# A change to a kernel

A Trainium2 kernel in Tile. Each change is traced through the code before it is run; then its result is given, and at the end why.

## The inputs

From the reference program:

~~~python
D_MODEL = 1024
BATCH = 1
SEQ = 128
DEPTH = 2
DEC_BATCH = 1
DEC_SEQ = 256
PAST_LEN = 128
GRID_W = 64
HEAD_DIM = 64
BRANCH_W = D_MODEL // 2
GLA_HEADS = 4
GLA_DV = BRANCH_W // GLA_HEADS
GLA_DK = GLA_DV // 2
GLA_LOWRANK = 16
GLA_TAU = 16.0
GLA_CHUNK = 32
SWA_Q_HEADS = BRANCH_W // HEAD_DIM
SWA_KV_HEADS = 2
SWA_GROUP = SWA_Q_HEADS // SWA_KV_HEADS
SWA_WINDOW = 128
SWA_BLOCK = 128
NA_HEADS = BRANCH_W // HEAD_DIM
NA_ROWS = 8
NA_COLS = 16
MLP_HIDDEN = 4 * D_MODEL
ROPE_BASE = 10000.0
EPS = 1e-6
Q_BLOCK = 128
SPLIT_SIZES = (
    GLA_HEADS * GLA_DK, GLA_HEADS * GLA_DK, GLA_HEADS * GLA_DV, GLA_HEADS * GLA_DV,
    GLA_LOWRANK, GLA_LOWRANK,
    SWA_Q_HEADS * HEAD_DIM, SWA_KV_HEADS * HEAD_DIM, SWA_KV_HEADS * HEAD_DIM,
    NA_HEADS * HEAD_DIM, NA_HEADS * HEAD_DIM, NA_HEADS * HEAD_DIM,
    D_MODEL, D_MODEL, D_MODEL,
)
IN_W = sum(SPLIT_SIZES)
kernel_name = "hybrid_prefix_diffusion_trunk_step"
~~~

The reference program's inputs, by name, type and shape:

~~~text
x_prompt: float32 [1, 128, 1024]
x_sample: float32 [1, 256, 1024]
state_gla: float32 [1, 2, 2, 4, 64, 128]
cache_swa_k: float32 [1, 2, 128, 2, 64]
cache_swa_v: float32 [1, 2, 128, 2, 64]
cache_na_k: float32 [1, 2, 128, 8, 64]
cache_na_v: float32 [1, 2, 128, 8, 64]
c: float32 [1, 1024]
c_ctx: float32 [1024]
w_mod: float32 [2, 1024, 6144]
b_mod: float32 [2, 6144]
norm1: float32 [2, 1024]
norm2: float32 [2, 1024]
w_in: float32 [2, 1024, 6944]
w_a2_f: float32 [2, 16, 256]
b_a_f: float32 [2, 256]
w_a2_b: float32 [2, 16, 256]
b_a_b: float32 [2, 256]
gla_onorm: float32 [2, 128]
qn_swa: float32 [2, 64]
kn_swa: float32 [2, 64]
sink_swa: float32 [2, 8]
qn_na: float32 [2, 64]
kn_na: float32 [2, 64]
rpb_na: float32 [2, 8, 15, 31]
w_pa: float32 [2, 512, 1024]
w_pb: float32 [2, 512, 1024]
w_pc: float32 [2, 512, 1024]
w_o: float32 [2, 1024, 1024]
w_fc1: float32 [2, 1024, 4096]
w_fc2: float32 [2, 4096, 1024]
~~~

## The kernel

This version passes the check below. Parts that the changes do not touch are left out, as marked.

~~~python
from contextlib import ExitStack
import numpy as np
import concourse.bass as bass
import concourse.tile as tile
from concourse import mybir
from concourse._compat import with_exitstack
F32 = mybir.dt.float32
F32R = mybir.dt.float32r
U8 = mybir.dt.uint8
I32 = mybir.dt.int32
AF = mybir.ActivationFunctionType
ALU = mybir.AluOpType
AX = mybir.AxisListType
D = 1024
KT = 8
T = 384
DEPTH = 2
HID = 4096
EPS = 1e-6
BIG = 1.0e30
LEVELS = (64, 32, 16, 8, 4, 2, 1)
OFF = dict(aq=0, ak=256, av=512, ar=1024, al=1536, bq=1568, bk=2080, bv=2208, cq=2336, ck=2848, cv=3360)
GOFF = dict(a=3872, b=4896, c=5920)
CONDS = ((0, slice(0, 128)), (1, slice(128, 384)))
_PAR = [("c", 16)]
# ... lines 26 to 28 left out
PAR = {}
# ... lines 30 to 33 left out
NPAR = _o
@with_exitstack
def trunk_kernel(ctx: ExitStack, tc: tile.TileContext, A: dict):
    nc = tc.nc
    PSUM = bass.MemoryType.PSUM
    pers = ctx.enter_context(tc.tile_pool(name="pers", bufs=1))
    wpool = ctx.enter_context(tc.tile_pool(name="wpool", bufs=3))
    small = ctx.enter_context(tc.tile_pool(name="small", bufs=4))
    npool = ctx.enter_context(tc.tile_pool(name="npool", bufs=1))
    pmm = ctx.enter_context(tc.tile_pool(name="pmm", bufs=4, space=PSUM))
    pbx = ctx.enter_context(tc.tile_pool(name="pbx", bufs=3, space=PSUM))
    pmd = ctx.enter_context(tc.tile_pool(name="pmd", bufs=1, space=PSUM))
    dram = ctx.enter_context(tc.tile_pool(name="dram", bufs=1, space=bass.MemoryType.DRAM))
    def act(out, in_, func=AF.Copy, **kw):
        nc.scalar.activation(out=out, in_=in_, func=func, **kw)
    def tt(out, a, b, op):
        nc.vector.tensor_tensor(out=out, in0=a, in1=b, op=op)
    def stt(out, a, s, b, op0, op1):
        nc.vector.scalar_tensor_tensor(out=out, in0=a, scalar=s, in1=b, op0=op0, op1=op1)
    def ts(out, a, s1, op0, s2=None, op1=None):
        if op1 is None:
            nc.vector.tensor_scalar(out, a, s1, None, op0=op0)
        else:
            nc.vector.tensor_scalar(out, a, s1, s2, op0=op0, op1=op1)
    def mm(out, lhsT, rhs, start=True, stop=True):
        nc.tensor.matmul(out, lhsT, rhs, start=start, stop=stop)
    def mid(ap, n):
        p, m = ap.shape
        return ap.rearrange("p (o m) -> p o m", o=1).to_broadcast([p, n, m])
    def last(ap, n):
        p, m = ap.shape
        return ap.rearrange("p (m o) -> p m o", o=1).to_broadcast([p, m, n])
    def load(name, shape, dt=F32):
        t = pers.tile(shape, dt, name=name)
        nc.sync.dma_start(out=t, in_=A[name])
        return t
    par = load("par", [128, NPAR])
    ident = load("ident", [128, 128])
    def P(n):
        return par[:, PAR[n]]
    xt = {}
    def alloc_x(ct):
        return pers.tile([128, T], F32, tag=f"x{ct}", name=f"x{ct}")
    xdram = dram.tile([D, T], F32, name="xdram")
    def load_x(ct, src):
        xt[ct] = alloc_x(ct)
        nc.sync.dma_start(out=xt[ct], in_=src[ct * 128:(ct + 1) * 128, :])
    for ct in range(KT):
        load_x(ct, A["x"])
    ones = pers.tile([128, 256], F32, name="ones")
    nc.vector.memset(ones, 1.0)
    sT = pers.tile([128, KT, 32], F32, name="sT")
    nc.gpsimd.memset(sT, 0.0)
    th = small.tile([128, 16], F32, tag="s16", name="th")
# ... lines 88 to 90 left out
    consts = {}
    def late_consts():
        consts["swam"] = load("swam", [128, 2, T])
        for name, shape in (("lvl", [128, len(LEVELS) * 128]), ("colok", [128, 64])):
            r = wpool.tile([128, 1024], F32, tag="raw", name="mraw", bufs=NRAW)[:, :shape[1]]
            nc.sync.dma_start(out=r, in_=A[name])
            consts[name] = pers.tile(shape, U8, name=name)
# ... lines 98 to 101 left out
        for i in range(2):
            t_ = pers.tile([128, 640], F32, name=f"tb{i}")
# ... lines 104 to 106 left out
    def rstd(ss, n, inv):
        xe = small.tile([128, 16], F32, tag="rx", name="rx")[:, :n]
        y = small.tile([128, 16], F32, tag="ry", name="ry")[:, :n]
        t = small.tile([128, 16], F32, tag="rt", name="rt")[:, :n]
        ts(xe, ss, inv, ALU.mult, EPS, ALU.add)
        ts(y.bitcast(I32), xe.bitcast(I32), -0.5, ALU.mult, 1597463007.0, ALU.add)
        ts(xe, xe, -0.5, ALU.mult)
        for _ in range(3):
            tt(t, y, y, ALU.mult)
            tt(t, t, xe, ALU.mult)
            stt(y, t, 1.5, y, ALU.add, ALU.mult)
        return y
    class Unit:
        alloc = None
        pre = None
        def __init__(self, srcs, comp, split=True, needs=()):
            self.srcs, self.comp, self.split, self.needs = srcs, comp, split, needs
        def load(self):
            if self.alloc:
                self.raw = self.alloc()
            else:
                self.raw = wpool.tile([128, 1024], F32, tag="raw", name="raw", bufs=NRAW)
            for dst, src in self.srcs:
                nc.sync.dma_start(out=dst(self.raw), in_=src)
        def cut(self):
            if not self.split:
                return
            self.hi = wpool.tile([128, 1024], F32R, tag="whi", name="whi", bufs=NHI)
            self.lo = wpool.tile([128, 1024], F32R, tag="wlo", name="wlo", bufs=NHI)
            n = self.n
            act(self.hi[:, :n], self.raw[:, :n])
            tt(self.lo[:, :n], self.raw[:, :n], self.hi[:, :n], ALU.subtract)
    units = []
    def add_unit(srcs, comp, n=1024, split=True, needs=()):
        u = Unit(srcs, comp, split, needs)
        u.n = n
        units.append(u)
    modcol = [pers.tile([128, 48, 2], F32, name=f"modcol{l}") for l in range(DEPTH)]
    a1 = [pers.tile([128, KT, 2], F32, name=f"a1_{l}") for l in range(DEPTH)]
    a2 = [pers.tile([128, KT, 2], F32, name=f"a2_{l}") for l in range(DEPTH)]
    g1 = [pers.tile([128, KT, 2], F32, name=f"g1_{l}") for l in range(DEPTH)]
    mdst = {}
    def mod_cols(l, acc, n, pt, dst, bias):
        for i in range(n):
            nc.tensor.transpose(pt[:, i, :], acc[:, i * 128:(i + 1) * 128], ident)
        v = pt.rearrange("p n (j r) -> p n r j", j=4)[:, :, 0:2, :]
        nc.vector.tensor_reduce(out=dst, in_=v, axis=AX.X, op=ALU.add)
        tt(dst, dst, last(bias, 2), ALU.add)
    def mod_units(l, cc, acc_alloc, raw_alloc=None):
        w = A["w_mod"][l].rearrange("(k p) n -> p k n", p=128)
        out = []
        for u in range(4):
            def comp(un, u=u):
                if u == 0:
                    mdst["ps"] = pmd.tile([128, 512], F32, tag="md", name="md")
# ... lines 162 to 166 left out
                if u == 3:
                    acc = acc_alloc()
                    act(acc, ps)
                    pc = pbx.tile([128, 4, 128], F32, tag="bx", name="pc")
# ... lines 171 to 183 left out
    def mod_first(kt, raws, acc_alloc):
        w = A["w_mod"][0].rearrange("(k p) n -> p k n", p=128)
        class U:
            needs, n, pre = (), 0, None
            def load(self):
                self.raw = []
                for s_ in range(2):
                    r = raws(s_)
                    nc.sync.dma_start(out=r, in_=w[:, :, s_ * D + kt * 128:s_ * D + kt * 128 + 128])
                    self.raw.append(r)
            def cut(self):
                pass
            def comp(self, _):
                ps = pmd.tile([128, 4, 128], F32, tag="md", name="md")
                for s_ in range(2):
                    for k in range(KT):
                        j = k % 4
                        mm(ps[32 * j:32 * j + 32, s_, :], sT[:, k, :], self.raw[s_][:, k, :], k < 4, k >= 4)
                acc = acc_alloc()[:, 0:256]
                act(acc, ps[:, 0:2, :].rearrange("p s n -> p (s n)"))
                m = modcol[0][:, 0:16, :].rearrange("p (s k) c -> p k s c", s=2)[:, kt]
                mod_cols(0, acc, 2, ps[:, 2:4, :], m, P("bm0")[:, 0:16].rearrange("p (s k) -> p k s", s=2)[:, kt])
                stt(a1[0][:, kt, :], m[:, 1, :], 1.0, P("n10")[:, kt:kt + 1].to_broadcast([128, 2]), ALU.add, ALU.mult)
        return U()
    nst = {}
    def norm_acc(ct):
        sq = npool.tile([128, T], F32, tag="nsq", name="nsq", bufs=2)
        act(sq, xt[ct], AF.Square)
        if ct == 0:
            nst["acc"] = npool.tile([128, T], F32, tag="nacc", name="nacc", bufs=1)
# ... lines 214 to 216 left out
        if ct < KT - 2:
            return
        src = nst["acc"] if ct == KT - 2 else sq
        ps = pbx.tile([128, 4], F32, tag="bx", name="nss")
        for t in range(3):
            mm(ps[:, t:t + 1], src[:, t * 128:(t + 1) * 128], ones[:, 0:1])
        if ct == KT - 2:
            nst["ss"] = small.tile([128, 4], F32, tag="nss", name="nsum", bufs=1)
            ts(nst["ss"][:, 0:3], ps[:, 0:3], 1.0 / D, ALU.mult, EPS, ALU.add)
        else:
            nst["ps"] = ps
    hs = {}
    def norm_head():
        n = small.tile([128, 16], F32, tag="nch", name="nch", bufs=1)
# ... lines 231 to 234 left out
        for _ in range(3):
            for c in range(3):
                c1 = slice(c, c + 1)
                stt(t[:, c1], y[:, c1], xh[:, c1], y[:, c1], ALU.mult, ALU.mult)
            stt(y, t, 1.5, y, ALU.add, ALU.mult)
        pr = pbx.tile([128, T], F32, tag="bx", name="nrs")
        for c in range(3):
            mm(pr[:, c * 128:(c + 1) * 128], y[:, c:c + 1].to_broadcast([128, 128]), ident)
        rs = npool.tile([128, T], F32, tag="nacc", name="nrb", bufs=1)
        act(rs, pr)
        nst["pr"], nst["rs"] = pr, rs
        hs["hh"] = pers.tile([128, KT, T], F32R, tag="hh", name="hh")
        hs["hl"] = pers.tile([128, KT, T], F32R, tag="hl", name="hl")
    def norm_kt(kt, sc, sh, halloc):
        hh, hl = hs["hh"][:, kt, :], hs["hl"][:, kt, :]
        u = npool.tile([128, T], F32, tag="nsq", name="nu", bufs=2)
        tt(u, xt[kt], nst["pr"] if kt == 0 else nst["rs"], ALU.mult)
        h = halloc()
        for c, s_ in CONDS:
            act(hh[:, s_], u[:, s_], AF.Identity, scale=sc[:, kt, c:c + 1], bias=sh[:, kt, c:c + 1])
            ts(h[:, s_], u[:, s_], sc[:, kt, c:c + 1], ALU.mult, sh[:, kt, c:c + 1], ALU.add)
        tt(hl, h, hh, ALU.subtract)
    tasks = []
    done = set()
    def spawn(name, gen):
        tasks.append((name, gen))
    def step(width=2):
        for name, gen in tasks[:width]:
            try:
                with tc.high_priority(offset=HP):
                    next(gen)
            except StopIteration:
                tasks.remove((name, gen))
                done.add(name)
    def drain(names):
        n = 0
        while not all(x in done for x in names):
            step()
            n += 1
            assert n < 100000
    def run(us, rate, la_load=4, la_cut=2):
        n = len(us)
        for i in range(-la_load, n):
            if i + la_load < n:
                us[i + la_load].load()
            if 0 <= i + la_cut < n and i + la_cut >= 0:
                us[i + la_cut].cut()
            if i >= 0:
                u = us[i]
                if u.needs:
                    drain(u.needs)
                if u.pre:
                    u.pre()
                u.comp(u)
                for _ in range(rate(i) if callable(rate) else rate):
                    step()
    def feat_units(w, c0, nk, xin, evac, first_needs=(), nc_=2):
        out = []
        stt_ = {}
        kk = 8 // nc_
        nu = nk // kk
        wid = 128 * nc_
        for u in range(nu):
            def comp(un, u=u):
                hh, hl = xin()
                for c in range(nc_):
                    if u == 0:
                        stt_[c] = pmm.tile([128, T], F32, tag="mm", name="mmf")
                    ps = stt_[c]
                    for i in range(kk):
                        kt = kk * u + i
                        a = i * wid + c * 128
                        wh, wl = un.hi[:, a:a + 128], un.lo[:, a:a + 128]
                        mm(ps, wh, hh(kt), kt == 0, False)
                        mm(ps, wh, hl(kt), False, False)
                        mm(ps, wl, hh(kt), False, kt == nk - 1)
                    if u == nu - 1:
                        evac(c, ps)
            src = w[u * kk * 128:(u + 1) * kk * 128, c0:c0 + wid].rearrange("(k p) n -> p k n", p=128)
            un = Unit([(lambda r: r.rearrange("p (k n) -> p k n", k=kk), src)], comp,
                      needs=first_needs if u == 0 else ())
            un.n = 1024
            out.append(un)
        return out
    def tok_units(l, pieces, evac):
# ... lines 320 to 323 left out
        for u in range(4):
            def comp(un, u=u):
                for t in range(3):
                    if u == 0:
                        stt_[t] = pmm.tile([128, 512], F32, tag="mm", name="mmt")
# ... lines 329 to 349 left out
    def h_in():
        hh, hl = hs["hh"], hs["hl"]
        return (lambda k: hh[:, k, :]), (lambda k: hl[:, k, :])
    def x_update(l, ct, ps, gate):
        for c, s in CONDS:
            stt(xt[ct][:, s], ps[:, s], gate[:, ct, c:c + 1], xt[ct][:, s], ALU.mult, ALU.add)
    def mixer(l, mp):
        M = {}
        us = []
        def mt(shape, tag, bufs, name, dt=F32):
            return mp.tile(shape, dt, tag=tag, name=name, bufs=bufs)
        def t2(name, n=512):
            return mt([128, 512], "t2", 4, name)[:, :n]
        def t3(name):
            return mt([128, 770], "t3", 6, name)
        def w25(name):
            return mt([128, 640], "w25", 4, name)
        def bx(shape, name):
            return pbx.tile(shape, F32, tag="bx", name=name)
# ... lines 369 to 382 left out
        def new_oT(m):
            M["oTh" + m] = mt([128, 4, T], "oTh", 2, "oTh", F32R)
            M["oTl" + m] = mt([128, 4, T], "oTl", 2, "oTl", F32R)
        def prep():
            kctx = t2("kctx", 128)
            nc.sync.dma_start(out=kctx, in_=A["cache_swa_k"][0, l].rearrange("t h d -> t (h d)"))
            nc.sync.dma_start(out=M["vB"][:, 3, :], in_=A["cache_swa_v"][0, l].rearrange("t h d -> t (h d)"))
            kc2 = t2("kc2")
            nc.sync.dma_start(out=kc2, in_=A["cache_na_k"][0, l].rearrange("t h d -> t (h d)"))
            nc.sync.dma_start(out=M["vC"][:, 3, :], in_=A["cache_na_v"][0, l].rearrange("t h d -> t (h d)"))
            rope = consts["rope"]
            tq = M["tq"]
            ts(M["gq"], P(f"qs{l}"), 0.125, ALU.mult)
            ts(M["gc"], P(f"qc{l}"), 0.125, ALU.mult)
            ts(M["on"], P(f"on{l}"), 0.5, ALU.mult)
            for i, (g, s) in enumerate(((P(f"qs{l}"), 0.125), (P(f"ks{l}"), 1.0))):
                gv = g.rearrange("p (a h e) -> p a h e", a=2, h=2)
                for t in range(2):
                    stt(tq[:, 2 * i, t, :], rope[:, 0, t, :], s, g, ALU.mult, ALU.mult)
                    sv = rope[:, 1, t, :].rearrange("p (a h e) -> p a h e", a=2, h=2)
                    ov = tq[:, 2 * i + 1, t, :].rearrange("p (a h e) -> p a h e", a=2, h=2)
                    for h in range(2):
                        stt(ov[:, :, h, :], sv[:, :, h, :], s, gv[:, :, 1 - h, :], ALU.mult, ALU.mult)
            yield
            ps = bx([128, 128], "pk")
            nc.tensor.transpose(ps, kctx, ident)
            act(M["kTB"][:, 384:512], ps)
            ps = bx([128, 4, 128], "pk")
            for j in range(4):
                nc.tensor.transpose(ps[:, j, :], kc2[:, j * 128:(j + 1) * 128], ident)
            act(M["kTC"][:, :, 128:256], ps)
            nc.vector.tensor_copy(M["kTC"][:, :, 512:640], M["kTC"][:, :, 128:256])
            yield
        def b_norm(t):
            a = qk[t]
            sq = t3("sq")[:, :640]
            act(sq, a, AF.Square)
            ss = small.tile([128, 16], F32, tag="ss", name="ss")
            nc.vector.tensor_reduce(out=ss[:, 0:10], in_=sq.rearrange("p (h d) -> p h d", d=64), axis=AX.X, op=ALU.add)
            yield
            y = rstd(ss[:, 0:10], 10, 1.0 / 64)
            a3 = a.rearrange("p (h d) -> p h d", d=64)
            tt(a3, a3, last(y, 64), ALU.mult)
            yield
            if t == 0:
                o = t3("bo")[:, :640]
                tt(o[:, :512].rearrange("p (j t d) -> p t j d", j=4, t=2), a[:, :512].rearrange("p (t j d) -> p t j d", t=2, j=4),
                   M["gq"].rearrange("p (o q d) -> p o q d", o=1, q=1).to_broadcast([128, 2, 4, 64]), ALU.mult)
                tt(o[:, 512:].rearrange("p (h d) -> p h d", d=64), a3[:, 8:10, :], mid(P(f"ks{l}"), 2), ALU.mult)
                nc.gpsimd.dma_start(out=A["o_swa_k"][l], in_=o[:, 512:])
                a = o
            else:
                o1, o2 = t3("o1")[:, :640], t3("o2")[:, :640]
                for i, (c0, nh) in enumerate(((0, 8), (512, 2))):
                    av = a[:, c0:c0 + nh * 64]
                    tC, tS = M["tq"][:, 2 * i, t - 1, :], M["tq"][:, 2 * i + 1, t - 1, :]
                    tt(o1[:, c0:c0 + nh * 64].rearrange("p (h d) -> p h d", d=64), av.rearrange("p (h d) -> p h d", d=64),
                       mid(tC, nh), ALU.mult)
                    a5 = av.rearrange("p (n a h e) -> p n a h e", a=2, h=2, e=16)
                    o5 = o2[:, c0:c0 + nh * 64].rearrange("p (n a h e) -> p n a h e", a=2, h=2, e=16)
                    s4 = tS.rearrange("p (o a h e) -> p o a h e", o=1, a=2, h=2)
                    for h in range(2):
                        tt(o5[:, :, :, h, :], a5[:, :, :, 1 - h, :], s4[:, :, :, h, :].to_broadcast([128, nh, 2, 16]), ALU.mult)
                v = "p (t j d) -> p t j d"
                tt(a[:, :512].rearrange("p (j t d) -> p t j d", j=4, t=2), o1[:, :512].rearrange(v, t=2, j=4),
                   o2[:, :512].rearrange(v, t=2, j=4), ALU.add)
                tt(a[:, 512:], o1[:, 512:], o2[:, 512:], ALU.add)
            yield
            ps = bx([128, 4, 128], "pq")
            for j in range(4):
                nc.tensor.transpose(ps[:, j, :], a[:, j * 128:(j + 1) * 128], ident)
            act(M["qTB"][:, :, t * 128:(t + 1) * 128], ps)
            ps = bx([128, 128], "pk")
            nc.tensor.transpose(ps, a[:, 512:], ident)
            act(M["kTB"][:, t * 128:(t + 1) * 128], ps)
            yield
        def c_norm(t, z, isk):
            ss = small.tile([128, 16], F32, tag="ss", name="ss")
            sq = t2("csq")
            act(sq, z, AF.Square)
            nc.vector.tensor_reduce(out=ss[:, 0:8], in_=sq.rearrange("p (h d) -> p h d", d=64), axis=AX.X, op=ALU.add)
            yield
            y = rstd(ss[:, 0:8], 8, 1.0 / 64)
            z3 = z.rearrange("p (h d) -> p h d", d=64)
            tt(z3, z3, last(y, 64), ALU.mult)
            yield
            if isk and t == 0:
                kn = t2("kn")
                tt(kn.rearrange("p (h d) -> p h d", d=64), z3, mid(P(f"kr{l}"), 8), ALU.mult)
                nc.gpsimd.dma_start(out=A["o_na_k"][l], in_=kn)
            c0 = (0, 256, 384)[t]
            dst, g = (M["kTC"][:, :, c0:c0 + 128], P(f"kc{l}")) if isk else (M["qTC"][:, :, t * 128:(t + 1) * 128], M["gc"])
            ps = bx([128, 4, 128], "pq")
            for j in range(4):
                nc.tensor.transpose(ps[:, j, :], z[:, j * 128:(j + 1) * 128], ident)
            act(dst, ps, AF.Identity, scale=g)
            yield
        def attn_prompt(m):
            qT = M["qT" + m]
            for half in range(2):
                r = slice(64 * half, 64 * half + 64)
                ps = bx([128, 4, 128], "sp")
                for j in range(4):
                    kk = M["kTB"][r, 0:128] if m == "B" else M["kTC"][r, j, 0:128]
                    mm(ps[:, j, :], qT[r, j, 0:128], kk)
                mx = small.tile([128, 8], F32, tag="mx", name="mx")
                nc.vector.tensor_reduce(out=mx[:, 0:4], in_=ps, axis=AX.X, op=ALU.max)
                if m == "B":
                    sk = P(f"sink{l}")[:, 4 * half:4 * half + 4]
                    tt(mx[:, 0:4], mx[:, 0:4], sk, ALU.max)
                ts(mx[:, 4:8], mx[:, 0:4], -1.0, ALU.mult)
                pr = t2("pr")
                pr3 = pr.rearrange("p (j k) -> p j k", j=4)
                dn = small.tile([128, 8], F32, tag="dn", name="dn")
                for j in range(4):
                    act(pr3[:, j, :], ps[:, j, :], AF.Exp, bias=mx[:, 4 + j:5 + j], accum_out=dn[:, j:j + 1])
                if m == "B":
                    tt(dn[:, 4:8], sk, mx[:, 0:4], ALU.subtract)
                    act(dn[:, 4:8], dn[:, 4:8], AF.Exp)
                    tt(dn[:, 0:4], dn[:, 0:4], dn[:, 4:8], ALU.add)
                yield
                nc.vector.reciprocal(dn[:, 0:4], dn[:, 0:4])
                tt(pr3, pr3, last(dn[:, 0:4], 128), ALU.mult)
                pp = bx([128, 4, 128], "pp")
                for j in range(4):
                    nc.tensor.transpose(pp[:, j, :], pr3[:, j, :], ident)
                pT = t2("pT").rearrange("p (j k) -> p j k", j=4)
                act(pT, pp)
                yield
                po = bx([128, 4, 128], "po")
                for j in range(4):
                    v = M["vB"][:, 0, r] if m == "B" else M["vC"][:, 0, (2 * j + half) * 64:(2 * j + half) * 64 + 64]
                    mm(po[r, j, :], v, pT[:, j, :])
                act(M["oTh" + m][r, :, 0:128], po[r])
                tt(M["oTl" + m][r, :, 0:128], po[r], M["oTh" + m][r, :, 0:128], ALU.subtract)
                yield
        def attn_pair(m, j):
            qT = M["qT" + m]
            pv = []
            for half in range(2):
                r = slice(64 * half, 64 * half + 64)
                h = j + 4 * half if m == "B" else 2 * j + half
                if m == "C":
                    stg = t2("stg", 384)
                    rp = A["rpb"]
                    for pr in range(2):
                        nc.sync.dma_start(
                            out=stg[64 * pr:64 * pr + 64, :].rearrange("p (j c) -> p j c", j=6),
                            in_=bass.AP(tensor=rp.tensor,
                                        offset=rp.offset + l * 64 * 3720 + h * 465 + (5 - pr) * 31 + 15,
                                        ap=[[3719, 64], [31, 6], [1, 64]]))
                    tb = consts["tb"][h % 2]
                    nc.vector.copy_predicated(out=tb[:, 128:512].rearrange("p (j c) -> p j c", j=6),
                                              mask=mid(consts["colok"], 6),
                                              data=stg.rearrange("p (j c) -> p j c", j=6))
                sc = t3("sc").rearrange("p (t k) -> p t k", t=2)
                mx = small.tile([128, 4], F32, tag="mx2", name="mx2")
                dn = small.tile([128, 2], F32, tag="dn2", name="dn2")
                for t in range(2):
                    ps = bx([128, T], "ps")
                    q = qT[r, j, 128 + 128 * t:256 + 128 * t]
                    if m == "B":
                        mm(ps, q, M["kTB"][r, 128:512])
                        nc.vector.tensor_tensor_reduce(
                            out=sc[:, t, 0:T], in0=ps, in1=consts["swam"][:, t, :], scale=1.0,
                            scalar=P(f"sink{l}")[:, h:h + 1], op0=ALU.add, op1=ALU.max, accum_out=mx[:, t:t + 1])
                    else:
                        o = 256 - 128 * t
                        mm(ps, q, M["kTC"][r, j, o:o + T])
                        o = 256 - 256 * t
                        nc.vector.tensor_tensor_reduce(
                            out=sc[:, t, 0:T], in0=ps, in1=tb[:, o:o + T], scale=1.0,
                            scalar=-3.0e38, op0=ALU.add, op1=ALU.max, accum_out=mx[:, t:t + 1])
                yield
                n = T
                if m == "B":
                    n = T + 1
                    nc.vector.tensor_copy(sc[:, :, T:T + 1], P(f"sink{l}")[:, h:h + 1].to_broadcast([128, 2]).rearrange("p (t o) -> p t o", o=1))
                ts(mx[:, 2:4], mx[:, 0:2], -1.0, ALU.mult)
                for t in range(2):
                    act(sc[:, t, 0:n], sc[:, t, 0:n], AF.Exp, bias=mx[:, 2 + t:3 + t], accum_out=dn[:, t:t + 1])
                nc.vector.reciprocal(dn, dn)
                for t in range(2):
                    ts(sc[:, t, 0:T], sc[:, t, 0:T], dn[:, t:t + 1], ALU.mult)
                yield
                pT = t3("pT")[:, :768].rearrange("p (c q) -> p c q", c=3)
                for t in range(2):
                    pp = bx([128, 3, 128], "pp")
                    for c in range(3):
                        s = c if (m == "B" or t == 0) else (c + 2) % 3
                        nc.tensor.transpose(pp[:, s, :], sc[:, t, c * 128:(c + 1) * 128], ident)
                    act(pT[:, :, t * 128:(t + 1) * 128], pp)
                pv.append((r, 64 * half if m == "B" else 64 * h, pT))
                yield
            po = bx([128, 256], "po")
            for c in range(3):
                for r, o, pT in pv:
# ... lines 580 to 583 left out
        def gla_pre():
            ps = bx([32, T], "pal")
            for t in range(3):
                nc.tensor.transpose(ps[:, t * 128:(t + 1) * 128], M["al"][:, t, :], ident)
# ... lines 588 to 592 left out
            FP = mt([128, 2, 2, T], "qTB", 1, "FP")
            e = []
            for d in range(2):
                e.append(t3("e")[:, :768].rearrange("p (a t) -> p a t", a=2))
                for p in range(2):
                    ps = bx([128, T], "pz")
                    i = 2 * d + p
                    mm(ps, wa2[:, i * 128:(i + 1) * 128], alT)
                    b = P(f"ba{l}")[:, i:i + 1]
                    act(e[d][:, p, :], ps, AF.Abs, bias=b)
                    ts(FP[:, d, p, :], ps, b, ALU.add, 0.0, ALU.min)
                    yield
            for d in range(2):
                act(e[d], e[d], AF.Exp, scale=-1.0)
            for d in range(2):
                act(e[d], e[d], AF.Ln, bias=1.0)
            yield
            tot = mt([128, 2], "tot", 1, "tot")
            for d in range(2):
                tt(e[d], FP[:, d], e[d], ALU.subtract)
                for p in range(2):
                    L = e[d][:, p, :]
                    F = FP[:, d, p, :]
                    for c0, n in ((0, 128), (128, 256)):
                        if d == 0:
                            nc.vector.tensor_tensor_scan(F[:, c0:c0 + n], ones[:, 0:n], L[:, c0:c0 + n], 0.0, op0=ALU.mult, op1=ALU.add)
                        else:
                            nc.vector.memset(F[:, c0:c0 + 1], 0.0)
                            nc.vector.tensor_tensor_scan(F[:, c0 + 1:c0 + n], ones[:, 0:n - 1], L[:, c0:c0 + n - 1], 0.0, op0=ALU.mult, op1=ALU.add)
                    if d == 1:
                        tt(tot[:, p:p + 1], F[:, T - 1:T], L[:, T - 1:T], ALU.add)
                yield
            M["FP"], M["tot"] = FP, tot
        def gla_main():
            qa, ka = M["aqk"][:, 0:2, :], M["aqk"][:, 2:4, :]
            FP = M["FP"]
            S0 = mt([128, 2, 4, 128], "vC", 1, "S0")
            nc.vector.memset(S0, 0.0)
            for d in range(2):
                for hp in range(2):
                    nc.sync.dma_start(
                        out=S0[64 * hp:64 * hp + 64, d].rearrange("d (g h) v -> h d g v", h=2)[hp],
                        in_=A["state_gla"][0, l, d].rearrange("(g h) d v -> h d g v", h=2)[hp])
            As5 = mt([128, 5, 2, 2, 128], "kTC", 1, "As")
            As = [As5[:, i] for i in range(3)]
            def products(Q, K, t, put, c0=0, s=None):
                s = t if s is None else s
                for hp in range(2):
                    ps = bx([128, 2, 128], "pA")
                    r = slice(64 * hp, 64 * hp + 64)
                    for g in range(2):
                        mm(ps[:, g, :], K[r, g, s * 128 - c0:s * 128 - c0 + 128], Q[r, g, t * 128 - c0:t * 128 - c0 + 128])
                    put(hp, ps)
            for t in range(3):
                products(qa, ka, t, lambda hp, ps: act(As[t][:, hp], ps, AF.Copy, scale=2.0))
                yield
            def decay(b):
                E = []
                nb = 768 // (2 * b)
                for d in range(2):
                    v = FP[:, d, :, :].rearrange("p a (n w) -> p (a n) w", w=2 * b)
                    ref = v[:, :, b - 1 + d:b + d].to_broadcast([128, nb, 2 * b])
                    dv = t3("dd")[:, :768].rearrange("p (n w) -> p n w", w=2 * b)
                    tt(dv, v, ref, ALU.subtract)
                    act(dv[:, :, 0:b], dv[:, :, 0:b], AF.Exp, scale=-1.0 / 16)
                    act(dv[:, :, b:], dv[:, :, b:], AF.Exp, scale=1.0 / 16)
                    E.append(dv)
                return E
            E = decay(LEVELS[0])
            yield
            for li, b in enumerate(LEVELS):
                Q, K = t3("Q")[:, :768], t3("K")[:, :768]
                Qv, Kv = (z.rearrange("p (n w) -> p n w", w=2 * b) for z in (Q, K))
                qv, kv = (z.rearrange("p a (n w) -> p (a n) w", w=2 * b) for z in (qa, ka))
                h1, h2 = slice(0, b), slice(b, 2 * b)
                tt(Qv[:, :, h2], qv[:, :, h2], E[0][:, :, h2], ALU.mult)
                tt(Qv[:, :, h1], qv[:, :, h1], E[1][:, :, h1], ALU.mult)
# ... lines 670 to 672 left out
                if li + 1 < len(LEVELS):
                    E = decay(LEVELS[li + 1])
                yield
                for t in range(3):
                    products(Q3, K3, t, lambda hp, ps: nc.vector.copy_predicated(
                        out=As[t][:, hp], mask=mid(consts["lvl"][:, li, :], 2), data=ps))
                    yield
            E = []
            for d in range(2):
                dd = t3("dd")[:, :512].rearrange("p (a t) -> p a t", a=2)
                v = FP[:, d, :, 128:T]
                tt(dd, v, v[:, :, 127 + d:128 + d].to_broadcast([128, 2, 256]), ALU.subtract)
                act(dd[:, :, 0:128], dd[:, :, 0:128], AF.Exp, scale=-1.0 / 16)
                act(dd[:, :, 128:], dd[:, :, 128:], AF.Exp, scale=1.0 / 16)
                E.append(dd)
            yield
            Q, K = (t3("Q")[:, :512].rearrange("p (a t) -> p a t", a=2) for _ in range(2))
# ... lines 690 to 701 left out
            QS = []
            for d in range(2):
# ... lines 704 to 706 left out
                else:
                    tb_ = small.tile([128, 2], F32, tag="tots", name="tots")
# ... lines 709 to 714 left out
            KS = t3("ks")[:, :512].rearrange("p (d a t) -> p d a t", d=2, a=2)
            fb = small.tile([128, 2], F32, tag="tots", name="fb")
# ... lines 717 to 742 left out
            for t in range(3):
                po = bx([128, 4, 128], "poA")
                for h in range(4):
                    hv = slice(h * 128, (h + 1) * 128)
                    mm(po[:, h, :], As[t][:, h % 2, h // 2, :], M["vA"][:, t, hv], True, t == 0)
                    if t:
                        c = slice((t - 1) * 128, t * 128)
                        mm(po[:, h, :], Ax[t][:, h % 2, h // 2, :], M["vA"][:, 3 - t, hv], False, False)
                        mm(po[:, h, :], QS[0][:, h // 2, c], S0[:, 0, h, :], False, False)
                        mm(po[:, h, :], QS[1][:, h // 2, c], S0[:, 1, h, :], False, True)
                sq = t2("osq")
                sq3 = sq.rearrange("p (h v) -> p h v", h=4)
                act(sq3, po, AF.Square)
                ss = small.tile([128, 16], F32, tag="ss", name="ss")
                nc.vector.tensor_reduce(out=ss[:, 0:4], in_=sq3, axis=AX.X, op=ALU.add)
                y = rstd(ss[:, 0:4], 4, 1.0 / 128)
                o = t2("on")
# ... lines 760 to 762 left out
                yield
                ps = bx([128, 4, 128], "poT")
                for h in range(4):
                    nc.tensor.transpose(ps[:, h, :], o[:, h * 128:(h + 1) * 128], ident)
                c = slice(t * 128, (t + 1) * 128)
                act(M["oThA"][:, :, c], ps, AF.Identity, scale=M["on"])
                stt(M["oTlA"][:, :, c], ps, M["on"], M["oThA"][:, :, c], ALU.mult, ALU.subtract)
                yield
        def after(names, gen):
            while not all(n in done for n in names):
                yield
            yield from gen
        N = lambda s: f"{s}.{l}"
        def ev_c0(t, ps):
            act(M["al"][:, t, :], ps[:, 0:32])
            nc.vector.tensor_copy(qk[t][:, 512:640], ps[:, 32:160])
            nc.vector.tensor_copy(M["vB"][:, t, :], ps[:, 160:288])
            if t == 0:
                nc.gpsimd.dma_start(out=A["o_swa_v"][l], in_=M["vB"][:, 0, :])
                spawn(N("prep"), prep())
            spawn(N(f"bn{t}"), b_norm(t))
            if t == 2:
                new_oT("B")
                spawn(N("aBp"), after([N("bn0"), N("prep")], attn_prompt("B")))
                for j in range(4):
                    spawn(N(f"aB{j}"), after([N(f"bn{i}") for i in range(3)] + [N("prep")], attn_pair("B", j)))
        def ev_cq(t, ps):
            if t == 0:
                drain([N(f"bn{i}") for i in range(3)])
            q = w25("cq")[:, :512]
            act(q, ps)
            spawn(N(f"cq{t}"), c_norm(t, q, False))
        def ev_ck(t, ps):
            if t == 0:
                drain([N(f"cq{i}") for i in range(3)])
            k = w25("ck")[:, :512]
            nc.vector.tensor_copy(k, ps)
            spawn(N(f"ck{t}"), c_norm(t, k, True))
        def ev_cv(t, ps):
            act(M["vC"][:, t, :], ps)
            if t == 0:
                nc.gpsimd.dma_start(out=A["o_na_v"][l], in_=M["vC"][:, 0, :])
            if t == 2:
                new_oT("C")
                spawn(N("aCp"), after([N("ck0")], attn_prompt("C")))
                for j in range(4):
                    spawn(N(f"aC{j}"), after([N(f"ck{i}") for i in range(3)], attn_pair("C", j)))
                spawn(N("gpre"), after([N("aBp")] + [N(f"aB{j}") for j in range(4)], gla_pre()))
        M["sr"] = {}
        def ev_ar(t, ps):
            s = t2("srt")
            act(s, ps, AF.Tanh, scale=0.5)
            M["sr"][t] = w25("sr")[:, :512]
            stt(M["sr"][t], s, 1.0, ps, ALU.add, ALU.mult)
        def ev_aqk(i, ps):
            if i == 0:
                M["aqk"] = mt([128, 4, T], "aqk", 1, "aqk")
            act(M["aqk"][:, i, :], ps, AF.Copy, scale=0.125 if i < 2 else 1.0)
        fps = {}
        for kt in range(KT):
            def comp(un, kt=kt):
                if kt == 0:
                    for c in range(4):
                        fps[c] = pmm.tile([128, T], F32, tag="mm", name="mmf")
                    for t in range(3):
                        fps[4 + t] = bx([128, 512], "mmt")
                hh, hl = hs["hh"][:, kt, :], hs["hl"][:, kt, :]
                for c in range(4):
                    wh, wl = un.hi[:, c * 128:(c + 1) * 128], un.lo[:, c * 128:(c + 1) * 128]
                    mm(fps[c], wh, hh, kt == 0, False)
                    mm(fps[c], wl, hh, False, False)
                    mm(fps[c], wh, hl, False, kt == KT - 1)
                    if kt == KT - 1:
                        ev_aqk(c, fps[c])
                for t in range(3):
                    c = slice(t * 128, (t + 1) * 128)
                    ps = fps[4 + t]
                    wh, wl = un.hi[:, 512:1024], un.lo[:, 512:1024]
                    mm(ps, hh[:, c], wh, kt == 0, False)
                    mm(ps, hh[:, c], wl, False, False)
                    mm(ps, hl[:, c], wh, False, kt == KT - 1)
                    if kt == KT - 1:
# ... lines 845 to 856 left out
        def ev_av(t, ps):
            act(M["vA"][:, t, :], ps)
        us += tok_units(l, [(OFF["av"], 512)], ev_av)
        def ev_ar2(t, ps):
            ev_ar(t, ps)
            if t == 2:
                spawn(N("gmain"), after([N("gpre"), N("aCp")] + [N(f"aC{j}") for j in range(4)], gla_main()))
# ... lines 864 to 868 left out
        def o_in(m):
            def f():
                hh, hl = M["oTh" + m.upper()], M["oTl" + m.upper()]
                return (lambda k: hh[:, k, :]), (lambda k: hl[:, k, :])
            return f
        def ev_gate(cp):
            def f(c, ps):
                thr[2 * cp + c] = mt([128, T], "thr", 2, "thr")
                act(thr[2 * cp + c], ps, AF.Tanh, scale=0.5)
            return f
# ... lines 879 to 906 left out
        def m_in():
            def g(i):
                return lambda k: mh["lo" if k < 4 else "hi"][i][:, k % 4, :]
            return g(0), g(1)
        def ev_o(cp):
            def f(c, ps):
                ct = 2 * cp + c
                x_update(l, ct, ps, g1[l])
                norm_acc(ct)
            return f
# ... lines 917 to 919 left out
    def mlp(l, fp):
        h2 = {}
        us = []
        def ev1(hp):
            def f(c, ps):
                if not h2:
                    h2["h"] = fp.tile([128, 32, T], F32R, tag="h2h", name="h2h", bufs=1)
                    h2["l"] = fp.tile([128, 32, T], F32R, tag="h2l", name="h2l", bufs=1)
                i = 2 * hp + c
                r = fp.tile([128, T], F32, tag="rl", name="rl", bufs=2)
                act(r, ps, AF.Relu)
                tt(r, r, r, ALU.mult)
                act(h2["h"][:, i, :], r)
                tt(h2["l"][:, i, :], r, h2["h"][:, i, :], ALU.subtract)
            return f
        def h2_in():
            return (lambda k: h2["h"][:, k, :]), (lambda k: h2["l"][:, k, :])
        def ev2(cp):
            def f(c, ps):
                ct = 2 * cp + c
                x_update(l, ct, ps, modcol[l][:, 40:48, :])
                if l == DEPTH - 1:
                    nc.gpsimd.dma_start(out=A["o_y"][ct * 128:(ct + 1) * 128, :], in_=xt[ct])
                else:
                    nc.gpsimd.dma_start(out=xdram[ct * 128:(ct + 1) * 128, :], in_=xt[ct])
                    norm_acc(ct)
            return f
        us += feat_units(A["w_fc1"][l], 0, KT, h_in, ev1(0), nc_=4)
        for u, un in enumerate(us):
            def pre(u=u):
                if u == 0:
                    norm_head()
                for kt in (2 * u, 2 * u + 1):
                    norm_kt(kt, a2[l], modcol[l][:, 24:32, :],
                            lambda: fp.tile([128, T], F32, tag="rl", name="nh", bufs=2))
            un.pre = pre
        for hp in range(2, 16):
# ... lines 957 to 960 left out
    def weave(us, extra, start, every):
        out = []
        extra = list(extra)
        for i, u in enumerate(us):
            out.append(u)
            if i >= start and (i - start) % every == 0 and extra:
                out.append(extra.pop(0))
        return out + extra
    import contextlib
    sched = tc.manual_schedule() if MANUAL else contextlib.nullcontext()
    with sched:
        for ct in range(KT):
            norm_acc(ct)
        for l in range(DEPTH):
            with tc.tile_pool(name=f"mix{l}", bufs=1) as mp:
                us = mixer(l, mp)
                if l == 0:
                    n = [0]
                    def raws(s_):
                        tag, b_, w_ = (("oTh", 2, 1536), ("oTl", 2, 1536), ("kTC", 1, 2560), ("vC", 1, 2048))[(0, 1, 0, 1, 2, 3)[n[0] % 6]]
                        n[0] += 1
                        return mp.tile([128, w_], F32, tag=tag, name="mraw", bufs=b_)[:, :1024].rearrange("p (k n) -> p k n", k=KT)
                    def acc():
                        return mp.tile([128, 512], F32, tag="t2", name="macc", bufs=4)
# ... lines 985 to 990 left out
                    def start():
                        norm_head()
                        pre0()
                        late_consts()
# ... lines 995 to 998 left out
                    us = mix + weave(us, ex, 2, 2)
                else:
                    norm_head()
                run(us, RATE)
            with tc.tile_pool(name=f"mlp{l}", bufs=1) as fp:
                us = mlp(l, fp)
                if l + 1 < DEPTH:
                    ex = []
                    for cc in range(12):
                        ex += mod_units(l + 1, cc, lambda: fp.tile([128, 512], F32, tag="macc", name="macc", bufs=1),
                                        lambda: fp.tile([128, 1024], F32, tag="mraw", name="mraw", bufs=2))
                    us = weave(us, ex, 4, 1)
                run(us, 0)
HP = 100
MANUAL = False
NRAW = 3
NHI = 3
RATE = 3
def _consts():
    f = np.float32
    i = np.arange(128)
    swam = np.zeros((128, 2, 384), f)
    swam[:, 0, 128:256] = np.where(i[None, :] <= i[:, None], 0, -BIG)
    swam[:, 1, 0:128] = np.where(i[None, :] >= i[:, None], 0, -BIG)
    lvl = np.zeros((128, len(LEVELS), 128), f)
    for k, b in enumerate(LEVELS):
        blk = i // (2 * b)
        half = (i // b) % 2
        lvl[:, k, :] = (blk[:, None] == blk[None, :]) & (half[:, None] != half[None, :])
    cq = i % 64
    cs = np.clip(cq - 8, 0, 48)
    ck = np.arange(64)
    colok = ((ck[None, :] >= cs[:, None]) & (ck[None, :] < cs[:, None] + 16)).astype(f)
    n = np.arange(256)
    inv = (f(10000.0) ** (-np.arange(16, dtype=f) / f(16))).astype(f)
    ar = (n // 64).astype(f)[:, None] * inv[None, :]
    ac = (n % 64).astype(f)[:, None] * inv[None, :]
    cos = np.concatenate([np.cos(ar), np.cos(ar), np.cos(ac), np.cos(ac)], 1)
    sin = np.concatenate([-np.sin(ar), np.sin(ar), -np.sin(ac), np.sin(ac)], 1)
    rope = np.stack([cos, sin]).reshape(2, 2, 128, 64).transpose(2, 0, 1, 3).astype(f)
    return dict(ident=np.eye(128, dtype=f), swam=swam, lvl=lvl.reshape(128, -1), colok=colok, rope=rope)
def _layout(inputs):
    f = np.float32
# ... lines 1042 to 1045 left out
    def col(v):
        return v.reshape(-1, 128).T
    par[:, PAR["c"]] = np.stack([col(g["c_ctx"]), col(g["c"][0])], -1).reshape(128, 16)
    wa2 = np.zeros((DEPTH, 32, 512), f)
    for l in range(DEPTH):
# ... lines 1051 to 1053 left out
        par[:, PAR[f"bm{l}"]] = col(g["b_mod"][l])
        par[:, PAR[f"on{l}"]] = g["gla_onorm"][l][:, None]
        par[:, PAR[f"qc{l}"]] = np.tile(g["qn_na"][l], 2)[:, None]
        par[:, PAR[f"kc{l}"]] = np.tile(g["kn_na"][l], 2)[:, None]
        par[:, PAR[f"sink{l}"]] = g["sink_swa"][l][None, :]
        par[:, PAR[f"qs{l}"]] = g["qn_swa"][l][None, :]
        par[:, PAR[f"ks{l}"]] = g["kn_swa"][l][None, :]
# ... lines 1061 to 1070 left out
_OUTS = dict(o_y=(D, T), o_state=(DEPTH, 2, 4, 64, 128), o_swa_k=(DEPTH, 128, 128), o_swa_v=(DEPTH, 128, 128),
             o_na_k=(DEPTH, 128, 512), o_na_v=(DEPTH, 128, 512))
def _results(r):
    y = r["o_y"].T
    return (np.ascontiguousarray(y[None, :128]), np.ascontiguousarray(y[None, 128:]),
            r["o_state"][None],
            r["o_swa_k"].reshape(1, DEPTH, 128, 2, 64), r["o_swa_v"].reshape(1, DEPTH, 128, 2, 64),
            r["o_na_k"].reshape(1, DEPTH, 128, 8, 64), r["o_na_v"].reshape(1, DEPTH, 128, 8, 64))
def kernel(**inputs):
# ... lines 1080 to 1085 left out
    for k, a in _layout(inputs).items():
        arrays[f"in_{k}_dram"] = a
        aps[k] = nc.dram_tensor(f"in_{k}_dram", a.shape, _mybir.dt.from_np(a.dtype), kind="ExternalInput").ap()
    for k, s in _OUTS.items():
        aps[k] = nc.dram_tensor(f"out_{k}_dram", s, F32, kind="ExternalOutput").ap()
# ... lines 1091 to 1095 left out
~~~

## The check

Each version is built for the chip and then run in the instruction-level simulator with its race detector on. The run must end, and the outputs must be finite and agree with the reference within bounds. A version can fail by a data race, a semaphore race, a deadlock, NaN or inf, wrong values, a read of memory that it has not written, or a refusal by the build. The simulator fills memory that was never written with NaN and refuses most reads of bytes that still belong to an earlier tile. Tile gives a tile its slot at its first write; tiles of one tag take their slots in the order in which the code first writes them, while other ready work may be reordered; a deadlock over slots is found when the kernel is built.

## Change 1, to the kernel above

~~~diff
--- before.py
+++ after.py
@@ -256,10 +256,18 @@
         tt(hl, h, hh, ALU.subtract)
     tasks = []
     done = set()
-    def spawn(name, gen):
-        tasks.append((name, gen))
-    def step(width=2):
-        for name, gen in tasks[:width]:
+    fronts = set()
+    def spawn(name, gen, front=False):
+        if front:
+            k = 0
+            while k < len(tasks) and tasks[k][0] in fronts:
+                k += 1
+            tasks.insert(k, (name, gen))
+            fronts.add(name)
+        else:
+            tasks.append((name, gen))
+    def step(width=None):
+        for name, gen in tasks[:width or WIDTH]:
             try:
                 with tc.high_priority(offset=HP):
                     next(gen)
@@ -276,9 +284,11 @@
         n = len(us)
         for i in range(-la_load, n):
             if i + la_load < n:
-                us[i + la_load].load()
+                with tc.high_priority(offset=HL):
+                    us[i + la_load].load()
             if 0 <= i + la_cut < n and i + la_cut >= 0:
-                us[i + la_cut].cut()
+                with tc.high_priority(offset=HC):
+                    us[i + la_cut].cut()
             if i >= 0:
                 u = us[i]
                 if u.needs:
@@ -479,12 +489,14 @@
             yield
         def attn_prompt(m):
             qT = M["qT" + m]
-            for half in range(2):
+            pss = [bx([128, 4, 128], "sp") for _ in range(2)]
+            for j in range(4):
+                for half in range(2):
+                    r = slice(64 * half, 64 * half + 64)
+                    kk = M["kTB"][r, 0:128] if m == "B" else M["kTC"][r, j, 0:128]
+                    mm(pss[half][:, j, :], qT[r, j, 0:128], kk)
+            for half, ps in enumerate(pss):
                 r = slice(64 * half, 64 * half + 64)
-                ps = bx([128, 4, 128], "sp")
-                for j in range(4):
-                    kk = M["kTB"][r, 0:128] if m == "B" else M["kTC"][r, j, 0:128]
-                    mm(ps[:, j, :], qT[r, j, 0:128], kk)
                 mx = small.tile([128, 8], F32, tag="mx", name="mx")
                 nc.vector.tensor_reduce(out=mx[:, 0:4], in_=ps, axis=AX.X, op=ALU.max)
                 if m == "B":
@@ -519,10 +531,10 @@
         def attn_pair(m, j):
             qT = M["qT" + m]
             pv = []
-            for half in range(2):
-                r = slice(64 * half, 64 * half + 64)
-                h = j + 4 * half if m == "B" else 2 * j + half
-                if m == "C":
+            heads = [j, j + 4] if m == "B" else [2 * j, 2 * j + 1]
+            rows = [slice(0, 64), slice(64, 128)]
+            if m == "C":
+                for tb, h in zip(consts["tb"], heads):
                     stg = t2("stg", 384)
                     rp = A["rpb"]
                     for pr in range(2):
@@ -531,28 +543,24 @@
                             in_=bass.AP(tensor=rp.tensor,
                                         offset=rp.offset + l * 64 * 3720 + h * 465 + (5 - pr) * 31 + 15,
                                         ap=[[3719, 64], [31, 6], [1, 64]]))
-                    tb = consts["tb"][h % 2]
                     nc.vector.copy_predicated(out=tb[:, 128:512].rearrange("p (j c) -> p j c", j=6),
                                               mask=mid(consts["colok"], 6),
                                               data=stg.rearrange("p (j c) -> p j c", j=6))
-                sc = t3("sc").rearrange("p (t k) -> p t k", t=2)
-                mx = small.tile([128, 4], F32, tag="mx2", name="mx2")
+            scs = [t3("sc").rearrange("p (t k) -> p t k", t=2) for _ in range(2)]
+            mxs = [small.tile([128, 4], F32, tag="mx2", name="mx2") for _ in range(2)]
+            for t in range(2):
+                ps = [bx([128, T], "ps") for _ in range(2)]
+                o = 256 - 128 * t
+                for r, p_ in zip(rows, ps):
+                    mm(p_, qT[r, j, 128 + 128 * t:256 + 128 * t], M["kTB"][r, 128:512] if m == "B" else M["kTC"][r, j, o:o + T])
+                o = 256 - 256 * t
+                for i, h in enumerate(heads):
+                    bias, floor = ((consts["swam"][:, t, :], P(f"sink{l}")[:, h:h + 1]) if m == "B" else
+                                   (consts["tb"][i][:, o:o + T], -3.0e38))
+                    nc.vector.tensor_tensor_reduce(out=scs[i][:, t, 0:T], in0=ps[i], in1=bias, scale=1.0, scalar=floor,
+                                                   op0=ALU.add, op1=ALU.max, accum_out=mxs[i][:, t:t + 1])
+            for half, (r, h, sc, mx) in enumerate(zip(rows, heads, scs, mxs)):
                 dn = small.tile([128, 2], F32, tag="dn2", name="dn2")
-                for t in range(2):
-                    ps = bx([128, T], "ps")
-                    q = qT[r, j, 128 + 128 * t:256 + 128 * t]
-                    if m == "B":
-                        mm(ps, q, M["kTB"][r, 128:512])
-                        nc.vector.tensor_tensor_reduce(
-                            out=sc[:, t, 0:T], in0=ps, in1=consts["swam"][:, t, :], scale=1.0,
-                            scalar=P(f"sink{l}")[:, h:h + 1], op0=ALU.add, op1=ALU.max, accum_out=mx[:, t:t + 1])
-                    else:
-                        o = 256 - 128 * t
-                        mm(ps, q, M["kTC"][r, j, o:o + T])
-                        o = 256 - 256 * t
-                        nc.vector.tensor_tensor_reduce(
-                            out=sc[:, t, 0:T], in0=ps, in1=tb[:, o:o + T], scale=1.0,
-                            scalar=-3.0e38, op0=ALU.add, op1=ALU.max, accum_out=mx[:, t:t + 1])
                 yield
                 n = T
                 if m == "B":
@@ -637,12 +645,13 @@
             As = [As5[:, i] for i in range(3)]
             def products(Q, K, t, put, c0=0, s=None):
                 s = t if s is None else s
+                ps = [bx([128, 2, 128], "pA") for _ in range(2)]
+                for g in range(2):
+                    for hp in range(2):
+                        r = slice(64 * hp, 64 * hp + 64)
+                        mm(ps[hp][:, g, :], K[r, g, s * 128 - c0:s * 128 - c0 + 128], Q[r, g, t * 128 - c0:t * 128 - c0 + 128])
                 for hp in range(2):
-                    ps = bx([128, 2, 128], "pA")
-                    r = slice(64 * hp, 64 * hp + 64)
-                    for g in range(2):
-                        mm(ps[:, g, :], K[r, g, s * 128 - c0:s * 128 - c0 + 128], Q[r, g, t * 128 - c0:t * 128 - c0 + 128])
-                    put(hp, ps)
+                    put(hp, ps[hp])
             for t in range(3):
                 products(qa, ka, t, lambda hp, ps: act(As[t][:, hp], ps, AF.Copy, scale=2.0))
                 yield
@@ -779,8 +788,8 @@
             nc.vector.tensor_copy(M["vB"][:, t, :], ps[:, 160:288])
             if t == 0:
                 nc.gpsimd.dma_start(out=A["o_swa_v"][l], in_=M["vB"][:, 0, :])
-                spawn(N("prep"), prep())
-            spawn(N(f"bn{t}"), b_norm(t))
+                spawn(N("prep"), prep(), front=FRONT)
+            spawn(N(f"bn{t}"), b_norm(t), front=FRONT)
             if t == 2:
                 new_oT("B")
                 spawn(N("aBp"), after([N("bn0"), N("prep")], attn_prompt("B")))
@@ -791,13 +800,13 @@
                 drain([N(f"bn{i}") for i in range(3)])
             q = w25("cq")[:, :512]
             act(q, ps)
-            spawn(N(f"cq{t}"), c_norm(t, q, False))
+            spawn(N(f"cq{t}"), c_norm(t, q, False), front=FRONT)
         def ev_ck(t, ps):
             if t == 0:
                 drain([N(f"cq{i}") for i in range(3)])
             k = w25("ck")[:, :512]
             nc.vector.tensor_copy(k, ps)
-            spawn(N(f"ck{t}"), c_norm(t, k, True))
+            spawn(N(f"ck{t}"), c_norm(t, k, True), front=FRONT)
         def ev_cv(t, ps):
             act(M["vC"][:, t, :], ps)
             if t == 0:
@@ -1009,7 +1018,11 @@
                                         lambda: fp.tile([128, 1024], F32, tag="mraw", name="mraw", bufs=2))
                     us = weave(us, ex, 4, 1)
                 run(us, 0)
-HP = 100
+HP = 0
+FRONT = True
+WIDTH = 3
+HC = 0
+HL = 0
 MANUAL = False
 NRAW = 3
 NHI = 3
~~~

### Trace

1. Hunks in order.
 - `spawn` gains `front`, a set `fronts` and an insert position; `step` takes `width or WIDTH`.
 - `run` wraps `load()` and `cut()` in `tc.high_priority` with `HL` and `HC`; tags `raw`, `whi`, `wlo`.
 - `attn_prompt` takes two `bx` tiles `pss` at once, and its matmuls alternate halves.
 - `attn_pair` computes both halves' scores before the first yield: two `stg` (`t2`), two `sc` (`t3`), two `mx2`, two `bx` per `t`.
 - `products` takes two `bx` tiles and alternates `hp`.
 - `prep`, `bn`, `cq`, `ck` are spawned with `front=FRONT`.
 - Constants: `HP` 100→0, `WIDTH=3`, `FRONT=True`, `HC=HL=0`.

2. Names. `WIDTH`, `FRONT`, `HC`, `HL` are module globals, read only when the kernel is traced, after the file's end has defined them. In `spawn`, `k` skips only leading names in `fronts`, so `prep, bn0, bn1, bn2` keep their order ahead of everything else. `tasks[:width or WIDTH]` is a copy, so `tasks.remove` during the loop is harmless.

3. Can a drain spin for ever? `after` waits only on names spawned earlier or moved in front: `aBp` on `bn0` and `prep`, `gpre` on the `aB` tasks, `gmain` on `gpre` and the `aC` tasks. The head of the list is therefore always able to advance, and `assert n < 100000` is not approached.

4. Indices in `attn_pair`. Before, `h = j + 4*half` for B and `2*j + half` for C; `heads` gives the same two values. `tb` was `consts["tb"][h % 2]`, and for C `h % 2` equals `half`, so `zip(consts["tb"], heads)` and `consts["tb"][i]` select the same tables if the object is a list. The line that builds it is in the part of `late_consts` left out; indexing by 0 and 1 fits a list. Offsets: `o` is 256 then 128 for `kTC`, 256 then 0 for `tb`, as before. `pv` still gets `(r, 64*half or 64*h, pT)`.

5. Could a second pair overwrite `tb` before the first has read it? Both `copy_predicated` calls and all four `tensor_tensor_reduce` reads are emitted before the first `yield`; the next pair's write follows in code order and is tracked on the same tile. There is no gap for another generator between them.

6. PSUM writes from two row tiles. Operands on partitions 0–63 and 64–127 use different row groups, and the Trainium skill's PSUM page warns that different row tiles may not write one bank at the same time. Here `pss[0]` and `pss[1]`, `ps[0]` and `ps[1]` in both other places, are separate pool tiles, each padded to a bank. A slot is reused by the other row tile only after a Vector or Scalar reader has released it. Every score matmul is a single group with start and stop, so clearing written bits by a sibling column group cannot lose a partial sum.

7. `bx` has 3 slots. Which tile lives across yields? In `attn_prompt`, `pss[1]` is read only in the fourth step, after half 0's `pp` and `po`. Its Exp writes `pr`, a `t2` tile that comes after half 0's `pT`, which needs `pp`. So `pss[1]` truly occupies one slot while `pp`, `po` and the neighbours use two.
 First tiles of `aBp` and the pairs: `sp0, sp1`, half 0's `pp` and `po`, then four `ps` per pair. `sp0` frees by its Exp; `ps[0]` and `ps[1]` take the two remaining slots, and each frees by its own reduce. The pairs' own `pp` follow them. It closes with two slots.

8. Could two prompts each hold a `pss[1]`, leaving one slot? `aBp` stands ahead of `aB0..aB3`, and `aCp` after them. `aCp` enters a window of 3 only when at most two of those remain; `aBp` always steps whenever a pair does and needs seven steps, a pair eight. Thus `aBp` has ended by then. Only one such holder exists.

9. `t3` has 6 slots; three pairs hold six `sc`. In step 3 a pair needs `pT`. Is it stuck? `pT` can take the slot of its own `sc[0]`, which frees after the transposes into both `pp` tiles. Those two `pp` need two `bx` slots at once without evacuation: three pairs in the window means no prompt is live, so three slots exist. With a prompt live only two pairs run: four `sc` plus two `pT` make 6. Later each pair holds `sc1 + pT0`, then `pT0 + pT1`: two each.

10. Does `gpre` break that count? It starts after all `aB` and stands after `aC3`, so the window is at most `aC2, aC3, gpre`: 2 + 2 + two `e` = 6. The `e` slots come from `aC1`'s two `pT`, freed by its `po`, which precedes in `bx` order. The pairs again reuse their own `sc` slots.

11. `mx2` has 4 slots and three pairs want 6. The third pair's two wait for the first and second pairs' half 0. Their release is `ts` and Exp, which need only `dn2` tiles and no `bx` or `t3`; so a `bx` tile waiting in the third pair does not block it. `dn2` is first written in the softmax step and freed there.

12. `t2` has 4 slots. One `pr` or `pT`, plus four `stg` from two pairs: each `stg` is freed by its `copy_predicated`, which waits at most on the preceding pair's reduces, and those have earlier `bx` slots. `kctx` and `kc2` live one step in `prep`. `csq` frees in its own step.

13. Fronts and paused tasks. Started non-front tasks remain a prefix of at most three; the `c_norm` fronts add one short-lived `bx` tile each, evacuated by an `act`. `w25`: `cq` tiles wait on `qk` tiles that `bn` releases, and `drain` has emitted those already.

14. `products`: `put(hp, ps[hp])` runs at once, with `t` and `li` bound at that moment. Two tiles of three slots, each freed by its own `act` or `copy_predicated`.

15. Priorities: `HP=0`, `HC=0`, `HL=0` change ready order only; first writes keep code order per tag. The Trainium skill does not say how an offset of zero is treated. The units that free `oThB` are partly left out, and the printed lines show no dependence of them on `gmain`.

16. Weighing. No race, uninitialised read or index error was found. The riskiest new access is `pss[1]` kept across yields together with full `t3` occupancy; it is closed by the width of 3 and the order `aBp`, `aB*`, `aCp`. The expectation is a pass, with a slot deadlock as the remaining possibility.

Verdict before the run: it passes the check (chance of passing: 77 in 100).

### Result

The version passed the check.

## Why change 1 passed

A near version read memory that it had not written, or went out of bounds:

~~~text
RuntimeError: Attempt to read data for sbuf tensor gq_161 (id: 46) accessed memory that's uninitialized
~~~

From that version to this one (the hunks that bear on the fault; 5 others are left out):

~~~diff
--- before.py
+++ after.py
@@ -790,5 +789,5 @@
             if t == 0:
                 nc.gpsimd.dma_start(out=A["o_swa_v"][l], in_=M["vB"][:, 0, :])
-                spawn(N("prep"), prep())
+                spawn(N("prep"), prep(), front=FRONT)
             spawn(N(f"bn{t}"), b_norm(t), front=FRONT)
             if t == 2:
~~~

The easiest break is the order in which generators are traced. `b_norm(0)` reads `M["gq"]` in its third step. `prep` writes it before its first `yield` with `ts(M["gq"], P(f"qs{l}"), 0.125, ALU.mult)`. `spawn(N(f"bn{t}"), b_norm(t), front=FRONT)` waits for nothing; only list position puts the write first in the trace.

The near version spawned `bn{t}` with `front=FRONT` but `prep` without it. Each `bn` then went ahead of `prep`, giving `bn0, bn1, bn2, prep`. With `tasks[:width or WIDTH]` and `WIDTH=3`, `prep` gets no step until a `bn` ends, so the read of `gq` is traced before its write. The message names tensor `gq_161`, and in the printed lines `b_norm(0)` holds the only read of `gq`; the message names no instruction.

In this version `spawn(N("prep"), prep(), front=FRONT)` comes first, and `while k < len(tasks) and tasks[k][0] in fronts` keeps the order `prep, bn0, bn1, bn2`. `prep` takes its first step before `bn0` takes its own. In the earlier kernel plain `tasks.append` after the same spawn order protected the read.

Tile orders a read behind a write already traced, and the simulator refuses most reads of bytes never written, this one of `gq` among them.

On a chip. No chip run of this version is shown, and a pass in the simulator leaves that open.

The trace in hindsight. The forecast was right. Step 2 decided it, with "`prep, bn0, bn1, bn2` keep their order ahead of everything else", but no step tied that order to `gq` or `tq`, and step 16 put the main risk on `pss[1]` instead.

Step 12 is false in "`kctx` and `kc2` live one step in `prep`": both are loaded before the first `yield` and transposed after it, so they span two steps. Its "four `stg` from two pairs" covers only a window with a prompt live; three C pairs want six.

Steps 4, 13 and 15 leaned on left-out lines: the building of `consts["tb"]`, the tag of `qk`, and the freeing of `oTh`. The pass settles the slot-deadlock doubts for this build.

To carry over. When a change moves some spawned generators to the front of a task list of limited width, check for each tile they read without an `after` that the generator writing it still takes its writing step earlier.
